# A change to a kernel

A Trainium2 kernel in Tile for eight cores. Each change is traced through the code before it is run; then its result is given, and at the end why.

## The inputs

From the reference program:

~~~python
D_MODEL = 1024
BATCH = 1
SEQ = 256
DEPTH = 1
ATTN_HEADS = 8
ATTN_HEAD_DIM = 128
ATTN_WIDTH = ATTN_HEADS * ATTN_HEAD_DIM
MOBA_BLOCK = 256
MOBA_TOPK = 3
Q_CHUNK = 128
REL_BUCKETS = 32
REL_MAX_DIST = 128
SSM_EXPAND = 2
SSM_INNER = SSM_EXPAND * D_MODEL
SSM_HEAD_DIM = 64
SSM_HEADS = SSM_INNER // SSM_HEAD_DIM
SSM_GROUPS = 8
SSM_HEADS_PER_GROUP = SSM_HEADS // SSM_GROUPS
SSM_STATE = 128
SSM_CONV = 4
SSM_CHUNK = 256
SSM_CONV_DIM = SSM_INNER + 2 * SSM_GROUPS * SSM_STATE
FFN_HIDDEN = 2816
FFN_RES = 0.5
N_BRANCH = 2
IN_PROJ_DIM = 3 * ATTN_WIDTH + SSM_INNER + SSM_CONV_DIM + SSM_HEADS + N_BRANCH * D_MODEL
N_MOD = 9
RMS_EPS = 1e-6
kernel_name = 'hybrid_moba_ssd_macaron_block'
~~~

The reference program's inputs, by name, type and shape, before any split over the cores:

~~~text
x: bfloat16 [1, 256, 1024]
c: bfloat16 [1, 1024]
w_ada: bfloat16 [1, 1024, 9216]
b_ada: bfloat16 [1, 9216]
ffn1_norm_pre: bfloat16 [1, 1024]
ffn1_w_in: bfloat16 [1, 1024, 5632]
ffn1_w_out: bfloat16 [1, 2816, 1024]
ffn1_norm_post: bfloat16 [1, 1024]
mix_norm_pre: bfloat16 [1, 1024]
w_in_mix: bfloat16 [1, 1024, 11296]
rel_bias: bfloat16 [32, 8]
conv_w: bfloat16 [1, 4, 4096]
conv_b: bfloat16 [1, 4096]
dt_bias: bfloat16 [1, 32]
a_log: bfloat16 [1, 32]
d_skip: bfloat16 [1, 32]
ssm_norm_w: bfloat16 [1, 2048]
proj_a: bfloat16 [1, 1024, 1024]
proj_b: bfloat16 [1, 2048, 1024]
w_out_mix: bfloat16 [1, 1024, 1024]
mix_norm_post: bfloat16 [1, 1024]
ffn2_norm_pre: bfloat16 [1, 1024]
ffn2_w_in: bfloat16 [1, 1024, 5632]
ffn2_w_out: bfloat16 [1, 2816, 1024]
ffn2_norm_post: bfloat16 [1, 1024]
~~~

## The kernel

This version passes the check below.

~~~python
import contextlib
import math
import numpy as np
import ml_dtypes
import concourse.bass as bass
from concourse import mybir
AF = mybir.ActivationFunctionType
OP = mybir.AluOpType
AX = mybir.AxisListType
BF = mybir.dt.bfloat16
F32 = mybir.dt.float32
CORES = ("core_a", "core_b", "hbm")
GROUPS = [list(range(8))]
EPS = 1e-6
AFTER = mybir.DependencyInfo(mybir.DependencyClass.Sync, mybir.DependencyReason.DATA)
LN_EXP = "natural_log_exp_and_others"
SILU = "silu_and_others"
PIECES = [(0, 4), (4, 6), (6, 8)]
SPLIT = [(0, 4), (4, 6), (6, 7), (7, 8)]
UP = [(0, 2), (2, 5), (5, 8)]
def input_shard_spec():
    return {
        "c": (None, CORES),
        "w_ada": (None, CORES, None),
        "ffn1_w_out": (None, CORES, None),
        "ffn2_w_out": (None, CORES, None),
        "proj_a": (None, CORES, None),
        "proj_b": (None, CORES, None),
        "rel_bias": (None, CORES),
        "dt_bias": (None, CORES),
        "a_log": (None, CORES),
        "d_skip": (None, CORES),
        "ssm_norm_w": (None, CORES),
    }
def _bucket(n):
    n = max(n, 0)
    if n < 16:
        return n
    v = np.log(np.float32(n) / np.float32(16)) / np.float32(math.log(128 / 16)) * np.float32(16)
    return min(16 + int(np.float32(v)), 31)
def _constants():
    ident = np.eye(128, dtype=np.float32)
    anti = np.fliplr(ident)
    s = np.arange(128)[:, None]
    tri = (s <= np.arange(256)[None, :]).astype(np.float32)
    onehot = np.zeros((128, 384), np.float32)
    for i in range(384):
        rel = 255 - i
        onehot[_bucket(rel), i] = 1.0
        if rel < 0:
            onehot[:, i] = 0.0
            onehot[32, i] = -1e30
    strict = (s > np.arange(128)[None, :]).astype(np.float32)
    late = np.concatenate([anti, tri, tri[:, :128], strict], axis=1)
    return [m.astype(ml_dtypes.bfloat16) for m in (ident, late, onehot[:33])]
def kernel(tc, ins, outs):
    nc = tc.nc
    out = outs[0]
    with (
        tc.sbuf_pool(name="sb", bufs=1) as sb,
        tc.tile_pool(name="ps", bufs=8, space=bass.MemoryType.PSUM) as pp,
        tc.tile_pool(name="dr", bufs=1, space=bass.MemoryType.DRAM) as dr,
        tc.manual_schedule(),
    ):
        def T(name, shape, dt=BF, tag=None):
            return sb.tile(shape, dt, name=name, tag=tag or name)
        def P(name, shape=None, dt=F32):
            return pp.tile(shape or [128, 512], dt, name=name, tag="ps")
        mm = nc.tensor.matmul
        c_ident, c_late, c_onehot = _constants()
        ident_d = nc.inline_tensor(c_ident, name="kc_ident")
        onehot_d = nc.inline_tensor(c_onehot, name="kc_onehot")
        late_d = nc.inline_tensor(c_late, name="kc_late")
        ct = T("ct", [128, 1])
        ident = T("ident", [128, 128])
        late = T("late", [128, 640])
        onehot = T("onehot", [33, 384])
        vec1 = T("vec1", [80, 128])
        vec1b = T("vec1b", [40, 128])
        vec2 = T("vec2", [32, 128])
        x_all = T("x_all", [128, 2, 1024])
        x_loc = T("x_loc", [32, 1024])
        wada = T("wada", [128, 9216])
        w1 = T("w1", [128, 8, 2, 352])
        w1o = T("w1o", [128, 3, 1024])
        wqk = T("wqk", [128, 8, 2, 128])
        wvd = T("wvd", [128, 8, 132])
        wzx = T("wzx", [128, 8, 2, 256])
        wbc = T("wbc", [128, 8, 2, 128])
        wg = T("wg", [128, 8, 256])
        pa = T("pa", [128, 1024])
        pb = T("pb", [128, 2, 1024])
        wo = T("wo", [128, 8, 1024])
        w2 = T("w2", [128, 8, 2, 352])
        w2o = T("w2o", [128, 3, 1024])
        tabt = T("tabt", [33, 1])
        small = T("small", [128, 3, 4])
        dcol = T("dcol", [128, 2], F32)
        held = []
        def ld(**kw):
            d = nc.sync.dma_start(**kw)
            while held:
                tc.add_manual_dep(d.ins, held.pop().ins.name, AFTER, reason="load order")
        def hold(inst):
            held.append(inst)
        def load_first():
            lp = nc.gpsimd.dma_start
            lp(out=ident[:], in_=ident_d[:, :])
            lp(out=vec1[72:80, :], in_=ins["ffn1_norm_pre"][0].rearrange("(g p) -> g p", p=128))
            lp(out=tabt[0:32, :], in_=ins["rel_bias"][:, :])
            lp(out=onehot[:], in_=onehot_d[:, :])
            ld(out=x_all[:, 0, :], in_=ins["x"][0, 0:128, :])
            ld(out=x_all[:, 1, :], in_=ins["x"][0, 128:256, :])
            ld(out=vec1[0:72, :], in_=ins["b_ada"][0].rearrange("(g p) -> g p", p=128))
            ld(out=wada[:, 0:2048], in_=ins["w_ada"][0, :, 0:2048])
        def load_ffn_in(w, name, kts):
            wv = ins[name][0].rearrange("(kt p) (h c) -> p kt h c", p=128, h=2)
            for hh in range(2):
                ld(out=w[:, kts[0]:kts[-1] + 1, hh, :], in_=wv[:, kts[0]:kts[-1] + 1, hh, bass.ds(pid * 352, 352)])
        def load_ffn_out(w, name):
            ld(out=w[:, 0:2, :], in_=ins[name][0, 0:256, :].rearrange("(k p) f -> p k f", p=128))
            ld(out=w[0:96, 2, :], in_=ins[name][0, 256:352, :])
        def load_norms():
            norms = ["ffn1_norm_post", "mix_norm_pre", "mix_norm_post", "ffn2_norm_pre", "ffn2_norm_post"]
            for i, n in enumerate(norms):
                ld(out=vec1b[8 * i:8 * i + 8, :], in_=ins[n][0].rearrange("(g p) -> g p", p=128))
        wm = ins["w_in_mix"][0].rearrange("(kt p) c -> p kt c", p=128)
        def load_ssm_in():
            ld(out=wbc[:, 2:8, 1, :], in_=wm[:, 2:8, bass.ds(pid * 128 + 8192, 128)])
            ld(out=wzx[:, :, 1, :], in_=wm[:, :, bass.ds(pid * 256 + 5120, 256)])
            ld(out=wvd[:, :, 0:128], in_=wm[:, :, bass.ds(pid * 128 + 2048, 128)])
        def load_mixer():
            ld(out=wzx[:, :, 0, :], in_=wm[:, :, bass.ds(pid * 256 + 3072, 256)])
            ld(out=wg[:], in_=wm[:, :, bass.ds(pid * 256 + 9248, 256)])
            for j in (0, 1):
                ld(out=wqk[:, :, j, :], in_=wm[:, :, bass.ds(pid * 128 + 1024 * j, 128)])
            ld(out=pa[:], in_=ins["proj_a"][0])
            ld(out=pb[:], in_=ins["proj_b"][0].rearrange("(k p) f -> p k f", p=128))
            ld(out=wada[:, 5120:9216], in_=ins["w_ada"][0, :, 5120:9216])
        def load_wo(k0, k1):
            ld(out=wo[:, k0:k1, :], in_=ins["w_out_mix"][0, 128 * k0:128 * k1, :].rearrange("(k p) f -> p k f", p=128))
        def load_vec2(part):
            cw = ins["conv_w"][0]
            lp = nc.gpsimd.dma_start
            if part == 0:
                for j in range(4):
                    lp(out=vec2[2 * j:2 * j + 2, :], in_=cw[j, bass.ds(pid_pool * 256, 256)].rearrange("(a p) -> a p", p=128))
                return
            for i in range(2):
                lp(out=vec2[8 + 4 * i:12 + 4 * i, :], in_=cw[:, bass.ds(pid_pool * 128 + 2048 + 1024 * i, 128)])
                lp(out=vec2[18 + i:19 + i, :], in_=ins["conv_b"][0:1, bass.ds(pid_pool * 128 + 2048 + 1024 * i, 128)])
            lp(out=vec2[16:18, :], in_=ins["conv_b"][0, bass.ds(pid_pool * 256, 256)].rearrange("(a p) -> a p", p=128))
            lp(out=vec2[20:22, :], in_=ins["ssm_norm_w"][0].rearrange("(a p) -> a p", p=128))
        def load_small():
            ld(out=late[:], in_=late_d[:, :])
            for i, n in enumerate(["dt_bias", "a_log", "d_skip"]):
                nc.gpsimd.dma_start(out=small[:, i, :], in_=ins[n][0:1, :].partition_broadcast(128))
        anti = late[:, 0:128]
        tri = late[:, 128:384]
        trimask = late[:, 128:512]
        strict = late[:, 512:640]
        load_first()
        pid = nc.sync.partition_id()
        W1 = [[0, 1], [2, 3], [4, 5], [6, 7]]
        load_ffn_in(w1, "ffn1_w_in", W1[0])
        load_ffn_in(w1, "ffn1_w_in", W1[1])
        eps = T("eps", [128, 1], F32)
        ident32 = T("ident32", [128, 128], F32)
        ones = T("ones", [128, 128])
        onesd = T("onesd", [128, 128])
        onesg = T("onesg", [128, 128])
        xpad = T("xpad", [128, 4, 260])
        xtok = T("xtok", [128, 2, 4, 128])
        fill = T("fill", [128, 512])
        nc.vector.memset(fill[:], 1.0)
        nc.vector.memset(eps[:], EPS)
        nc.vector.memset(ones[:], 1.0)
        nc.vector.memset(onesd[:], 1.0 / 1024)
        nc.vector.memset(onesg[:], 1.0 / 256)
        nc.vector.memset(xpad[:, :, 0:3], 0.0)
        nc.vector.memset(xtok[:], 0.0)
        nc.vector.memset(tabt[32:33, :], 1.0)
        def warm(n, behind=None):
            ps = P("warm")
            rows = 128 if behind is None else behind.shape[1]
            for _ in range(n):
                mm(ps[0:rows, :], lhsT=fill[:, 0:128] if behind is None else behind, rhs=fill[:], start=True, stop=True)
        warm(9)
        nc.scalar.preload_act_table_set(LN_EXP)
        nc.scalar.dma_start(out=ct[:], in_=ins["c"][:, :].rearrange("o p -> p o"))
        ce = T("ce", [128, 1], F32)
        cs = T("cs", [128, 1])
        def ada_matmuls(g0, g1, name, ps=None, base=None):
            ps = ps or P(name + "_ps")
            base = g0 if base is None else base
            for g in range(g0, g1):
                mm(ps[:, g - base:g - base + 1], lhsT=wada[:, g * 128:(g + 1) * 128], rhs=cs[:], start=True, stop=True)
            return ps
        def ada_sum(ps, g0, g1, name):
            n = g1 - g0
            mine = T(name + "_mine", [128, n], F32)
            last = nc.vector.tensor_tensor(mine[:], ps[:, 0:n], vt[:, g0:g1], OP.add)
            return mine, T(name + "_all", [128, 8, n], F32), last
        def ada_partial(g0, g1, name):
            return ada_sum(ada_matmuls(g0, g1, name), g0, g1, name)
        vt = T("vt", [128, 120], F32)
        mod = T("mod", [128, 72], F32)
        def ada_finish(every, g0, g1):
            nc.vector.tensor_reduce(mod[:, g0:g1], every[:].rearrange("p r g -> p g r"), axis=AX.X, op=OP.add)
        def gather(cc, i, dst, src):
            inc = cc.remote_dma_broadcast_einops(dst[:], src[:], remote_sem=cc.sems[i], repeat="R p f -> S p R f")
            cc.wait_inc(cc.sems[i], inc, acquire=[dst[:]])
        ss = T("ss", [128, 3], F32)
        sqx = T("sqx", [128, 2, 1024], tag="sA")
        rs = T("rs", [128, 2], F32)
        xn = T("xn", [128, 2, 1024], tag="sB")
        def x_rstd(t):
            nc.scalar.activation(rs[:, t:t + 1], ss[:, t:t + 1], AF.Ln, bias=eps[:], scale=1.0 / 1024)
            nc.scalar.activation(rs[:, t:t + 1], rs[:, t:t + 1], AF.Exp, scale=-0.5)
        nc.scalar.activation(sqx[:, 0, :], x_all[:, 0, :], AF.Square, accum_out=ss[:, 0:1])
        nc.scalar.activation(ce[:], ct[:], AF.Exp, scale=-1.0)
        x_rstd(0)
        nc.scalar.activation(sqx[:, 1, 576:1024], x_all[:, 1, 576:1024], AF.Square, accum_out=ss[:, 1:2])
        nc.vector.scalar_tensor_tensor(sqx[:, 1, 0:576], x_all[:, 1, 0:576], 1.0, x_all[:, 1, 0:576], OP.mult, OP.mult, accum_out=ss[:, 2:3])
        nc.vector.tensor_scalar(ce[:], ce[:], 1.0, None, OP.add)
        nc.vector.reciprocal(ce[:], ce[:])
        nc.vector.tensor_tensor(cs[:], ce[:], ct[:], OP.mult)
        nc.vector.tensor_scalar(xn[:, 0, :], x_all[:, 0, :], rs[:, 0:1], None, OP.mult)
        nc.vector.tensor_tensor(ss[:, 1:2], ss[:, 1:2], ss[:, 2:3], OP.add)
        x_rstd(1)
        vps = P("vps", [128, 128], BF)
        nc.tensor.transpose(vps[:, 0:80], vec1[:], ident[0:80, 0:80])
        nc.vector.tensor_scalar(vt[:, 0:72], vps[:, 0:72], 0.125, None, OP.mult)
        nc.vector.tensor_copy(vt[:, 72:80], vps[:, 72:80])
        vts = vt[:, 0:72].rearrange("p (g c) -> p g c", c=24)[:, :, 8:16]
        nc.vector.tensor_scalar(vts, vts, 0.125, None, OP.add)
        nc.scalar.activation(xn[:, 1, 512:1024], x_all[:, 1, 512:1024], AF.Copy, scale=rs[:, 1:2])
        xps = [P(f"xps{q}", [128, 2, 256], BF) for q in range(4)]
        def x_transpose(t):
            for kt in range(8):
                nc.tensor.transpose(xps[kt // 2][:, kt % 2, t * 128:(t + 1) * 128], xn[:, t, kt * 128:(kt + 1) * 128], ident[:])
        mine1, every1, sent1 = ada_partial(0, 16, "ada1")
        nc.vector.tensor_scalar(xn[:, 1, 0:512], x_all[:, 1, 0:512], rs[:, 1:2], None, OP.mult)
        with tc.collective(replica_groups=GROUPS, shared_outs=[every1[:]], sems=1) as cc:
            pid_pool = nc.gpsimd.partition_id()
            load_vec2(0)
            gather(cc, 0, every1, mine1)
            load_vec2(1)
        x_transpose(0)
        x_transpose(1)
        wps = P("wps")
        mm(wps[0:1, 0:384], lhsT=tabt[:], rhs=onehot[:], start=True, stop=True)
        wrow = T("wrow", [1, 384])
        nc.scalar.activation(wrow[:], wps[0:1, 0:384], AF.Copy)
        wdr = dr.tile([1, 384], BF, name="wdr")
        hank = T("hank", [128, 256])
        warm(3)
        hold(sent1)
        for ch in W1[2:]:
            load_ffn_in(w1, "ffn1_w_in", ch)
        ld(out=wdr[:], in_=wrow[:])
        load_ffn_out(w1o, "ffn1_w_out")
        hsrc = wdr[:]
        ld(out=hank[:], in_=bass.AP(tensor=hsrc.tensor, offset=hsrc.offset, ap=[[1, 128], [1, 256]]))
        ld(out=wada[:, 2048:5120], in_=ins["w_ada"][0, :, 2048:5120])
        ld(out=wbc[:, :, 0, :], in_=wm[:, :, bass.ds(pid * 128 + 7168, 128)])
        load_small()
        ld(out=x_loc[:], in_=ins["x"][0, bass.ds(pid * 32, 32), :])
        load_norms()
        ld(out=wvd[:, :, 128:132], in_=wm[:, :, bass.ds(pid * 4 + 9216, 4)])
        ld(out=wbc[:, 0:2, 1, :], in_=wm[:, 0:2, bass.ds(pid * 128 + 8192, 128)])
        for g in (8, 0):
            nc.vector.tensor_reduce(mod[:, g:g + 8], every1[:, :, g:g + 8].rearrange("p r g -> p g r"), axis=AX.X, op=OP.add)
        A1 = T("A1", [128, 8], F32)
        nc.vector.tensor_tensor(A1[:], mod[:, 8:16], vt[:, 72:80], OP.mult)
        u1 = T("u1", [128, 8, 256], tag="rB")
        for kt in range(8):
            src = xps[kt // 2][:, kt % 2, :]
            if kt // 2 % 2 == 1:
                nc.scalar.activation(u1[:, kt, :], src, AF.Identity, bias=mod[:, kt:kt + 1], scale=A1[:, kt:kt + 1])
            else:
                nc.vector.tensor_scalar(u1[:, kt, :], src, A1[:, kt:kt + 1], mod[:, kt:kt + 1], OP.mult, OP.add)
        nc.scalar.preload_act_table_set(SILU)
        stt = nc.vector.scalar_tensor_tensor
        def a2a(cc, i, dst, src):
            inc = cc.remote_dma_broadcast_einops(dst[:], src[:].rearrange("p s a t -> p s (a t)"), remote_sem=cc.sems[i], rearrange="R p S f -> S p R f")
            cc.wait_inc(cc.sems[i], inc, acquire=[dst[:]])
        def ffn(name, rhs, w, wout, chunks, extra=None, follow=()):
            hid = T(name + "_hid", [128, 3, 256], tag="ffn_hid")
            sil = T(name + "_sil", [128, 3, 256], F32, tag="ffn_sil")
            acc = [[P(f"{name}_h{m}{hh}") for hh in range(2)] for m in range(3)]
            for c, ch in enumerate(chunks):
                for m in range(3):
                    rows = 128 if m < 2 else 96
                    for hh in range(2):
                        for kt in ch:
                            mm(acc[m][hh][0:rows, 0:256], lhsT=w[:, kt, hh, m * 128:m * 128 + rows], rhs=rhs(kt), start=kt == 0, stop=kt == 7)
            for m in range(3):
                rows = 128 if m < 2 else 96
                nc.scalar.activation(sil[0:rows, m, :], acc[m][0][0:rows, 0:256], AF.Silu)
                nc.vector.tensor_tensor(hid[0:rows, m, :], sil[0:rows, m, :], acc[m][1][0:rows, 0:256], OP.mult)
            sent = [T(f"{name}_snd{i}", [128, 8, e - b, 32], tag=f"ffn_snd{i}") for i, (b, e) in enumerate(SPLIT)]
            rcv = [T(f"{name}_rcv{i}", [128, 8, (e - b) * 32], tag=f"ffn_rcv{i}") for i, (b, e) in enumerate(SPLIT)]
            outs_ = [r[:] for r in rcv] + ([extra[1][:]] if extra else []) + [x[:] for x in follow]
            stack = contextlib.ExitStack()
            cc = stack.enter_context(tc.collective(replica_groups=GROUPS, shared_outs=outs_, sems=len(outs_)))
            for i, (f0, f1) in enumerate(SPLIT):
                n = f1 - f0
                yp = [P(f"{name}_y{ft}") for ft in range(f0, f1)]
                order = [(k, b) for b in range(n) for k in (0, 1)] + [(2, b) for b in range(n)] if i == 0 else [(k, b) for b in range(n) for k in range(3)]
                for k, b in order:
                    rows = 128 if k < 2 else 96
                    mm(yp[b][:, 0:256], lhsT=wout[0:rows, k, (f0 + b) * 128:(f0 + b + 1) * 128], rhs=hid[0:rows, k, :], start=k == 0, stop=k == 2)
                for b in range(n):
                    last = evac_send(sent[i], b, yp[b], [(0, 2), (0,), (), (0,)][i])
                a2a(cc, i, rcv[i], sent[i])
            nc.scalar.preload_act_table_set(LN_EXP)
            if extra:
                gather(cc, 4, extra[1], extra[0]())
            if not follow:
                stack.close()
            yt = [P(f"{name}_yt{i}") for i in range(3)]
            def reduced(i):
                for j, (b, e) in enumerate(SPLIT):
                    if not PIECES[i][0] <= b < PIECES[i][1]:
                        continue
                    c = slice((b - PIECES[i][0]) * 32, (e - PIECES[i][0]) * 32)
                    for r in range(8):
                        mm(yt[i][:, c], lhsT=ident[:], rhs=rcv[j][:, r, :], start=r == 0, stop=r == 7)
                return yt[i][:, 0:(PIECES[i][1] - PIECES[i][0]) * 32]
            return reduced, last, (cc, len(outs_) - len(follow), stack.close)
        def evac_send(snd, a, ps, on_act=(0, 2)):
            src = ps[:, 0:256].rearrange("p (s t) -> p s t", s=8)
            if a in on_act:
                return nc.scalar.activation(snd[:, :, a, :], src, AF.Copy)
            return nc.vector.tensor_copy(snd[:, :, a, :], src)
        def v3(ap, n=8):
            return ap.rearrange("p (a t) -> p a t", a=n)
        def bcf(vec, n=8):
            return vec.unsqueeze(2).to_broadcast([128, n, 32])
        def bct(vec):
            return vec.unsqueeze(1).to_broadcast([128, 8, 32])
        Wt = T("Wt", [128, 3, 32], F32)
        nc.vector.memset(Wt[:, 0, :], 1.0)
        def u_all(name):
            return [T(f"{name}_ua{i}", [128, 8, (e - b) * 32], tag=f"ua{i}") for i, (b, e) in enumerate(UP)]
        def part(ua, kt):
            i = next(i for i, (b, e) in enumerate(UP) if b <= kt < e)
            j = kt - UP[i][0]
            return ua[i][:, :, j * 32:(j + 1) * 32]
        class Bridge:
            def __init__(self, name, hprev):
                self.name, self.hp = name, hprev
                self.sq0 = T(name + "_sq0", [128, 256], tag="br_sq0")
                nc.scalar.activation(self.sq0[:], hprev[:], AF.Square)
                self.sq = T(name + "_sq", [128, 256], tag="br_sq")
                self.cr = T(name + "_cr", [128, 256], tag="br_cr")
                self.ya = T(name + "_ya", [128, 256], F32, tag="br_ya")
                self.ys = []
            def modulation(self, G, A):
                name = self.name
                self.G = G
                self.A = A
                self.ga = T(name + "_ga", [128, 8], F32, tag="br_ga")
                self.g1 = T(name + "_g1", [128, 8], tag="br_g1")
                self.g2 = T(name + "_g2", [128, 8], tag="br_g2")
                self.hpa = T(name + "_hpa", [128, 256], F32, tag="br_hpa")
                stt(self.g2[:], G, 1.0 / 1024, G, OP.mult, OP.mult)
                nc.vector.tensor_scalar(self.g1[:], G, 1.0 / 512, None, OP.mult)
            def modulation_pre(self):
                nc.vector.tensor_tensor(self.ga[:], self.G, self.A, OP.mult)
            def piece(self, y, a0, a1):
                c = slice(a0 * 32, a1 * 32)
                nc.scalar.activation(self.sq[:, c], y, AF.Square)
                nc.vector.tensor_tensor(self.cr[:, c], y, self.hp[:, c], OP.mult)
                self.ys.append((y, a0, a1))
            def pre_hpa(self, eng=nc.vector):
                eng.tensor_tensor(v3(self.hpa[:]), v3(self.hp[:]), bcf(self.A), OP.mult)
            def apply(self, B, early, nwarm, opened=None):
                name = self.name
                u = [T(f"{name}_u{i}", [128, (e - b) * 32], tag=f"br_u{i}") for i, (b, e) in enumerate(UP)]
                if opened:
                    ua, (cc, base, done) = opened
                else:
                    ua, base = u_all(name), 0
                    stack = contextlib.ExitStack()
                    done = stack.close
                    cc = stack.enter_context(tc.collective(replica_groups=GROUPS, shared_outs=[x[:] for x in ua], sems=3))
                if not early:
                    self.pre_hpa(nc.gpsimd)
                ps, pq = P(name + "_ss"), P(name + "_qs")
                for a in range(8):
                    mm(pq[:, 0:32], lhsT=onesd[:], rhs=self.sq0[:, a * 32:(a + 1) * 32], start=a == 0, stop=a == 7)
                for a in range(8):
                    mm(ps[:, 0:32], lhsT=onesd[:], rhs=self.sq[:, a * 32:(a + 1) * 32], start=a == 0, stop=a == 7)
                for k, (g, x) in enumerate([(self.g1, self.cr), (self.g2, self.sq)]):
                    for a in range(8):
                        mm(pq[:, 32 + 32 * k:64 + 32 * k], lhsT=g[:, a:a + 1].to_broadcast([128, 128]), rhs=x[:, a * 32:(a + 1) * 32], start=a == 0, stop=a == 7)
                warm(nwarm[0])
                ln = T(name + "_ln", [128, 32], F32, tag="br_ln")
                nc.scalar.activation(ln[:], ps[:, 0:32], AF.Ln, bias=eps[:])
                nc.scalar.activation(Wt[:, 1, :], ln[:], AF.Exp, scale=-0.5)
                nc.scalar.activation(Wt[:, 2, :], ln[:], AF.Exp, scale=-1.0)
                for y, a0, a1 in self.ys:
                    c = slice(a0 * 32, a1 * 32)
                    nc.vector.tensor_tensor(v3(self.ya[:, c], a1 - a0), v3(y, a1 - a0), bcf(self.ga[:, a0:a1], a1 - a0), OP.mult)
                pr = T(name + "_pr", [128, 3, 32], F32, tag="br_pr")
                sm2 = T(name + "_s2", [128, 32], F32, tag="br_s2")
                nc.vector.tensor_tensor(pr[:], pq[:, 0:96].rearrange("p (k t) -> p k t", k=3), Wt[:], OP.mult)
                wb = Wt[:, 1, :].unsqueeze(1).to_broadcast([128, 4, 32])
                nc.vector.tensor_tensor(v3(self.ya[:, 0:128], 4), v3(self.ya[:, 0:128], 4), wb, OP.mult)
                nc.vector.tensor_reduce(sm2[:], pr[:].rearrange("p k t -> p t k"), axis=AX.X, op=OP.add)
                nc.vector.tensor_tensor(v3(self.ya[:, 128:256], 4), v3(self.ya[:, 128:256], 4), wb, OP.mult)
                nc.vector.tensor_scalar(sm2[:], sm2[:], 0.0, None, OP.max)
                r = T(name + "_r", [128, 32], F32, tag="br_r")
                nc.scalar.activation(r[:], sm2[:], AF.Ln, bias=eps[:])
                nc.scalar.activation(r[:], r[:], AF.Exp, scale=-0.5)
                nc.vector.tensor_tensor(self.ya[:], self.ya[:], self.hpa[:], OP.add)
                for i, (b, e) in enumerate(UP):
                    n = e - b
                    c = slice(b * 32, e * 32)
                    nc.vector.tensor_tensor(v3(self.ya[:, c], n), v3(self.ya[:, c], n), r[:].unsqueeze(1).to_broadcast([128, n, 32]), OP.mult)
                    last = nc.vector.tensor_tensor(v3(u[i][:], n), v3(self.ya[:, c], n), bcf(B[:, b:e], n), OP.add)
                    gather(cc, base + i, ua[i], u[i])
                done()
                self.residual_pre()
                if nwarm[1]:
                    warm(nwarm[1], u[0][:])
                return ua, last
            def residual_pre(self):
                self.h = h = T(self.name + "_h", [128, 256], F32)
                for y, a0, a1 in self.ys:
                    c = slice(a0 * 32, a1 * 32)
                    nc.vector.tensor_tensor(v3(h[:, c], a1 - a0), v3(y, a1 - a0), bcf(self.G[:, a0:a1], a1 - a0), OP.mult)
            def residual(self):
                h = self.h
                nc.vector.tensor_tensor(v3(h[:]), v3(h[:]), bct(Wt[:, 1, :]), OP.mult)
                nc.vector.tensor_tensor(h[:], h[:], self.hp[:], OP.add)
                return h
        v2 = T("v2", [128, 22], F32)
        diag = T("diag", [128, 4, 128])
        diagd = T("diagd", [128, 2, 128])
        aneg = T("aneg", [128, 4], F32)
        nc.vector.tensor_copy(ident32[:], ident[:])
        def mix_const1():
            v2ps = P("v2ps", [128, 32], BF)
            nc.tensor.transpose(v2ps[:, 0:22], vec2[0:22, :], ident[0:22, 0:22])
            nc.vector.tensor_copy(v2[:], v2ps[:, 0:22])
        every2 = T("ada2a_all", [128, 8, 24], F32)
        h0 = T("h0", [128, 256], F32)
        vbps = P("vbps", [128, 128], BF)
        def ada2a_send():
            nc.tensor.transpose(vbps[:, 0:40], vec1b[:], ident[0:40, 0:40])
            mine, _, _ = ada_partial(16, 40, "ada2a")
            nc.vector.tensor_copy(vt[:, 80:120], vbps[:, 0:40])
            mix_const1()
            return mine
        ua1 = u_all("b1")
        y1, sent, opened = ffn("f1", lambda kt: u1[:, kt, :], w1, w1o, W1, (ada2a_send, every2), ua1)
        hold(sent)
        load_ssm_in()
        hl_ps = P("hl_ps", [128, 8, 32], BF)
        for a in range(8):
            nc.tensor.transpose(hl_ps[:, a, :], x_loc[0:32, a * 128:(a + 1) * 128], ident[0:32, 0:32])
        nc.vector.tensor_copy(v3(h0[:]), hl_ps[:])
        br = Bridge("b1", h0)
        G1 = T("G1", [128, 8], F32)
        Am = T("Am", [128, 8], F32)
        Gm = T("Gm", [128, 8], F32)
        A2 = T("A2", [128, 8], F32)
        G2 = T("G2", [128, 8], F32)
        ada_finish(every2, 16, 40)
        br.piece(y1(0), *PIECES[0])
        stt(G1[:], mod[:, 16:24], 0.5, vt[:, 80:88], OP.mult, OP.mult)
        nc.vector.tensor_tensor(Am[:], mod[:, 32:40], vt[:, 88:96], OP.mult)
        br.piece(y1(1), *PIECES[1])
        br.modulation(G1[:], Am[:])
        br.piece(y1(2), *PIECES[2])
        br.modulation_pre()
        um, sent = br.apply(mod[:, 24:32], False, (8, 0), (ua1, opened))
        h1 = br.residual()
        rm = lambda kt: part(um, kt)
        hold(sent)
        load_mixer()
        for a in range(2):
            nc.vector.tensor_copy(dcol[0:64, a:a + 1], small[0:64, 2, 2 * a:2 * a + 1])
            nc.vector.tensor_copy(dcol[64:128, a:a + 1], small[64:128, 2, 2 * a + 1:2 * a + 2])
        for a in range(2):
            nc.vector.tensor_scalar(diagd[:, a, :], ident[:], dcol[:, a:a + 1], None, OP.mult)
        nc.scalar.activation(aneg[:], small[:, 1, :], AF.Exp)
        nc.vector.tensor_scalar(aneg[:], aneg[:], -1.0, None, OP.mult)
        for j in range(4):
            nc.vector.tensor_scalar(diag[:, j, :], ident[:], v2[:, 8 + j:9 + j], None, OP.mult)
        def proj(name, lhs):
            ps = P(name)
            for kt in range(8):
                mm(ps[:, 0:256], lhsT=lhs(kt), rhs=rm(kt), start=kt == 0, stop=kt == 7)
            return ps
        uc = T("uc", [128, 8, 256])
        for i, (b, e) in enumerate(UP):
            nc.vector.tensor_copy(uc[:, b:e, :].rearrange("p k (r t) -> p r k t", r=8), um[i][:].rearrange("p r (k t) -> p r k t", k=e - b))
        conv_in = [
            (2, lambda kt: wbc[:, kt, 0, :]),
            (3, lambda kt: wbc[:, kt, 1, :]),
            (0, lambda kt: wzx[:, kt, 1, 0:128]),
            (1, lambda kt: wzx[:, kt, 1, 128:256]),
        ]
        cin = [P(f"cin{i}") for i, _ in conv_in]
        for b, e in UP:
            for n, (i, lhs) in enumerate(conv_in):
                for kt in range(b, e):
                    mm(cin[n][:, 0:256], lhsT=lhs(kt), rhs=rm(kt), start=kt == 0, stop=kt == 7)
        for n, (i, lhs) in enumerate(conv_in):
            if n % 2 == 0:
                nc.scalar.activation(xpad[:, i, 3:259], cin[n][:, 0:256], AF.Copy)
            else:
                nc.vector.tensor_copy(xpad[:, i, 3:259], cin[n][:, 0:256])
        vps2 = P("vps2")
        for t in range(2):
            for kt in range(8):
                mm(vps2[:, t * 132:t * 132 + 132], lhsT=uc[:, kt, t * 128:(t + 1) * 128], rhs=wvd[:, kt, :], start=kt == 0, stop=kt == 7)
        vd = vps2[:, 0:264].rearrange("p (t c) -> p t c", t=2)
        vtok = T("vtok", [128, 2, 128])
        xacc = {i: T(f"xacc{i}", [128, 256], F32) for i in (0, 1, 3)}
        xtap = T("xtap", [128, 4, 256], F32, tag="w1")
        for j in range(4):
            nc.scalar.activation(xtap[:, j, :], xpad[:, 3, j:j + 256], AF.Copy, scale=v2[:, 12 + j:13 + j])
        nc.gpsimd.tensor_tensor(xtap[:, 0:2, :], xtap[:, 0:2, :], xtap[:, 2:4, :], OP.add)
        nc.gpsimd.tensor_tensor(xacc[3][:], xtap[:, 0, :], xtap[:, 1, :], OP.add)
        def conv_tap(i, j):
            if j == 0:
                nc.vector.tensor_scalar(xacc[i][:], xpad[:, i, 0:256], v2[:, i:i + 1], None, OP.mult)
            else:
                nc.vector.scalar_tensor_tensor(xacc[i][:], xpad[:, i, j:j + 256], v2[:, 2 * j + i:2 * j + i + 1], xacc[i][:], OP.mult, OP.add)
        def conv_silu(i):
            nc.scalar.activation(xbc[:, i, :], xacc[i][:], AF.Silu, bias=v2[:, 16 + i:17 + i])
        conv_tap(0, 0)
        conv_tap(0, 1)
        dx = T("dx", [128, 2, 4], F32)
        nc.vector.tensor_tensor(dx[:], vd[:, :, 128:132], small[:, 0, :].unsqueeze(1).to_broadcast([128, 2, 4]), OP.add)
        dab = T("dab", [128, 2, 4], F32)
        nc.vector.scalar_tensor_tensor(dab[:], dx[:], -1.0, dx[:], OP.mult, OP.min)
        nc.scalar.activation(dab[:], dab[:], AF.Exp)
        nc.scalar.activation(dab[:], dab[:], AF.Ln, bias=1.0)
        nc.scalar.preload_act_table_set(SILU)
        conv_tap(0, 2)
        dts = T("dts", [128, 2, 4], F32)
        nc.vector.scalar_tensor_tensor(dts[:], dx[:], 0.0, dab[:], OP.max, OP.add)
        da = T("da", [128, 2, 4], F32)
        nc.vector.tensor_tensor(da[:], dts[:], aneg[:].unsqueeze(1).to_broadcast([128, 2, 4]), OP.mult)
        dab1 = T("dab1", [128, 4])
        nc.vector.tensor_copy(dab1[:], da[:, 1, :])
        dam = T("dam", [128, 2, 4, 128])
        def step_mask(eng, h):
            for t in range(2):
                eng.tensor_scalar(dam[:, t, h, :], strict, da[:, t, h:h + 1], None, OP.mult)
        for h in (2, 3):
            step_mask(nc.gpsimd, h)
        sA = [T(f"sA{i}", [128, 8, 4, 32], tag=["sA", "sA1"][i]) for i in range(2)]
        sB = [T(f"sB{i}", [128, 8, e - b, 32], tag=["sB", "sB1", "sB2"][i]) for i, (b, e) in enumerate(PIECES)]
        rG = T("rG", [128, 8, 64])
        rA = [T(f"rA{i}", [128, 8, 128]) for i in range(2)]
        rB = [T(f"rB{i}", [128, 8, (e - b) * 32], tag=["rB", "rB1", "rB2"][i]) for i, (b, e) in enumerate(PIECES)]
        every3 = T("ada2b_all", [128, 8, 32], F32)
        mt = T("mt", [128, 256])
        ma = T("ma", [128, 256], F32)
        mb = T("mb", [128, 256], F32)
        exchange = contextlib.ExitStack()
        cc = exchange.enter_context(tc.collective(replica_groups=GROUPS, shared_outs=[rG[:], rA[0][:], rA[1][:], every3[:]] + [r[:] for r in rB], sems=7))
        conv_tap(0, 3)
        for j in range(4):
            conv_tap(1, j)
        for h in (0, 1):
            step_mask(nc.vector, h)
        nc.scalar.activation(vtok[:], vd[:, :, 0:128], AF.Copy)
        xbc = T("xbc", [128, 4, 256])
        def conv(i):
            ps = P(f"cv{i}")
            for j in range(4):
                mm(ps[:, 0:256], lhsT=diag[:, j, :], rhs=xpad[:, i, j:j + 256], start=j == 0, stop=j == 3)
            nc.scalar.activation(xbc[:, i, :], ps[:, 0:256], AF.Silu, bias=v2[:, 16 + i:17 + i])
        conv(2)
        conv_silu(3)
        conv_silu(0)
        zs = T("zs", [128, 2, 256])
        for a in range(2):
            ps = proj(f"pz{a}", lambda kt: wzx[:, kt, 0, a * 128:(a + 1) * 128])
            nc.scalar.activation(zs[:, a, :], ps[:, 0:256], AF.Silu)
        conv_silu(1)
        nc.scalar.preload_act_table_set(LN_EXP)
        qT = T("qT", [128, 256])
        kT = T("kT", [128, 256])
        psq = proj("pq", lambda kt: wqk[:, kt, 0, :])
        psk = proj("pk", lambda kt: wqk[:, kt, 1, :])
        cbp = P("cbp")
        mm(cbp[:, 0:256], lhsT=xbc[:, 2, 0:128], rhs=xbc[:, 3, :], start=True, stop=True)
        mm(cbp[:, 256:384], lhsT=xbc[:, 2, 128:256], rhs=xbc[:, 3, 128:256], start=True, stop=True)
        nc.vector.tensor_scalar(qT[:], psq[:, 0:256], 128 ** -0.5, None, OP.mult)
        hold(nc.vector.tensor_copy(kT[:], psk[:, 0:256]))
        load_wo(0, 6)
        cbm = T("cbm", [128, 384])
        nc.vector.tensor_tensor(cbm[:], cbp[:, 0:384], trimask, OP.mult)
        xtp = P("xtp", [128, 2, 2, 128], BF)
        for t in range(2):
            for a in range(2):
                nc.tensor.transpose(xtp[:, t, a, :], xbc[:, a, t * 128:(t + 1) * 128], ident[:])
        segp = []
        def seg(h):
            ps = P(f"seg{h}")
            mm(ps[:, 0:256], lhsT=dam[:, 0, h, :], rhs=tri, start=True, stop=False)
            mm(ps[:, 128:256], lhsT=dab1[:, h:h + 1].to_broadcast([128, 128]), rhs=tri[:, 0:128], start=False, stop=True)
            mm(ps[:, 256:384], lhsT=dam[:, 1, h, :], rhs=tri[:, 0:128], start=True, stop=True)
            segp.append(ps)
        for h in range(4):
            seg(h)
        nc.vector.tensor_tensor(
            xtok[:].rearrange("p t h f -> p (t h f)").rearrange("p (m x c) -> p m x c", x=4, c=64)[:, :, 0::3, :],
            xtp[:].rearrange("p t a f -> p (t a f)").rearrange("p (m b c) -> p m b c", b=2, c=64),
            dts[:].rearrange("p t h -> p (t h)").rearrange("p (m b) -> p m b", b=2).unsqueeze(3).to_broadcast([128, 4, 2, 64]), OP.mult)
        dec = T("dec", [128, 4, 384])
        wt = T("wt", [128, 4, 384])
        def decay(h):
            nc.scalar.activation(dec[:, h, :], segp[h][:, 0:384], AF.Exp)
        def weights(h):
            nc.vector.tensor_tensor(wt[:, h, :], dec[:, h, :], cbm[:], OP.mult)
        gth = T("gth", [128, 2, 256], F32)
        gs = T("gs", [128, 8, 2, 32])
        def gate(a, k0=0, k1=8, ps=None):
            ps = ps or P(f"pg{a}")
            for kt in range(k0, k1):
                mm(ps[:, 0:256], lhsT=wg[:, kt, a * 128:(a + 1) * 128], rhs=rm(kt), start=kt == 0, stop=kt == 7)
            return ps
        def gate_clamp(a, ps):
            nc.vector.tensor_scalar(gth[:, a, :], ps[:, 0:256], -1.0, 80.0, OP.mult, OP.min)
        def gate_exp(a):
            nc.scalar.activation(gs[:, :, a, :], gth[:, a, :].rearrange("p (s t) -> p s t", s=8), AF.Exp)
        for h in range(4):
            decay(h)
        pT = T("pT", [128, 3, 128])
        pexp = T("pexp", [128, 2, 256])
        mx = T("mx", [128, 2], F32)
        sm = T("sm", [128, 2], F32)
        g = T("g", [128, 2, 256])
        gw = T("gw", [128, 2, 256])
        gn = T("gn", [128, 2, 256])
        gq = T("gq", [128, 2, 256])
        def ssd(a):
            ps = ysp[a]
            mm(ps[:, 0:256], lhsT=diagd[:, a, :], rhs=xbc[:, a, :], start=True, stop=False)
            for b in range(2):
                h = 2 * a + b
                mm(ps[:, 0:256], lhsT=xtok[:, 0, h, :], rhs=wt[:, h, 0:256], start=False, stop=False)
                mm(ps[:, 128:256], lhsT=xtok[:, 1, h, :], rhs=wt[:, h, 256:384], start=False, stop=b == 1)
        def gated(a):
            nc.vector.tensor_tensor(g[:, a, :], ysp[a][:, 0:256], zs[:, a, :], OP.mult)
            nc.scalar.activation(gq[:, a, :], g[:, a, :], AF.Square)
        for t in range(2):
            n = 128 * (t + 1)
            ps = P(f"sc{t}")
            mm(ps[:, 0:n], lhsT=qT[:, t * 128:(t + 1) * 128], rhs=kT[:, 0:n], start=True, stop=False)
            mm(ps[:, 0:n], lhsT=anti, rhs=hank[:, 256 - n:256], start=False, stop=True)
            nc.vector.tensor_reduce(mx[:, t:t + 1], ps[:, 0:n], axis=AX.X, op=OP.max, negate=True)
            nc.scalar.activation(pexp[:, t, 0:n], ps[:, 0:n], AF.Exp, bias=mx[:, t:t + 1], accum_out=sm[:, t:t + 1])
        pg0 = gate(0)
        for h in range(4):
            weights(h)
        nc.vector.reciprocal(sm[:], sm[:])
        for t in range(2):
            n = 128 * (t + 1)
            nc.vector.tensor_scalar(pexp[:, t, 0:n], pexp[:, t, 0:n], sm[:, t:t + 1], None, OP.mult)
        ysp = [P(f"ys{a}") for a in range(2)]
        ssd(0)
        gated(0)
        ssd(1)
        gated(1)
        for a in range(2):
            nc.gpsimd.tensor_scalar(gw[:, a, :], g[:, a, :], v2[:, 20 + a:21 + a], None, OP.mult)
        tps = P("tps", [128, 3, 128], BF)
        nc.tensor.transpose(tps[:, 0, :], pexp[:, 0, 0:128], ident[:])
        nc.tensor.transpose(tps[:, 1, :], pexp[:, 1, 0:128], ident[:])
        nc.tensor.transpose(tps[:, 2, :], pexp[:, 1, 128:256], ident[:])
        nc.vector.tensor_copy(pT[:], tps[:])
        gate_clamp(0, pg0)
        gate_exp(0)
        pg1 = gate(1, 0, 4)
        adap = ada_matmuls(40, 52, "ada2b")
        ops = P("ops")
        mm(ops[:, 0:256], lhsT=vtok[:, 0, :], rhs=pT[:, 0:2, :].rearrange("p a b -> p (a b)"), start=True, stop=False)
        mm(ops[:, 128:256], lhsT=vtok[:, 1, :], rhs=pT[:, 2, :], start=False, stop=True)
        att = T("att", [128, 256])
        nc.vector.tensor_copy(att[:], ops[:, 0:256])
        gss = P("gss")
        for a in range(2):
            mm(gss[:, 0:256], lhsT=onesg[:], rhs=gq[:, a, :], start=a == 0, stop=a == 1)
        ada_matmuls(52, 72, "ada2b", adap, 40)
        mine3 = T("ada2b_mine", [128, 32], F32)
        nc.vector.tensor_tensor(mine3[:], adap[:, 0:32], vt[:, 40:72], OP.add)
        gather(cc, 2, every3, mine3)
        gln = T("gln", [128, 256], F32)
        grs = T("grs", [128, 256])
        nc.scalar.activation(gln[:], gss[:, 0:256], AF.Ln, bias=eps[:])
        nc.scalar.activation(grs[:], gln[:], AF.Exp, scale=-0.5)
        for ft in range(8):
            ps = P(f"ya{ft}")
            mm(ps[:, 0:256], lhsT=pa[:, ft * 128:(ft + 1) * 128], rhs=att[:], start=True, stop=True)
            evac_send(sA[ft // 4], ft % 4, ps, [(0, 2), (0, 2, 3)][ft // 4])
            if ft % 4 == 3:
                a2a(cc, [1, 6][ft // 4], rA[ft // 4], sA[ft // 4])
            if ft == 3:
                nc.vector.tensor_tensor(gn[:], gw[:], grs[:].unsqueeze(1).to_broadcast([128, 2, 256]), OP.mult)
        gate(1, 4, 8, pg1)
        gate_clamp(1, pg1)
        gate_exp(1)
        a2a(cc, 0, rG, gs)
        for i, (f0, f1) in enumerate(PIECES):
            for b in range(f1 - f0):
                ft = f0 + b
                ps = P(f"yb{ft}")
                for k in range(2):
                    mm(ps[:, 0:256], lhsT=pb[:, k, ft * 128:(ft + 1) * 128], rhs=gn[:, k, :], start=k == 0, stop=k == 1)
                sent = evac_send(sB[i], b, ps)
            a2a(cc, 3 + i, rB[i], sB[i])
            if i == 1:
                hold(sent)
                load_wo(6, 8)
        exchange.close()
        hold(sent)
        load_ffn_in(w2, "ffn2_w_in", list(range(8)))
        br = Bridge("b2", h1)
        sg = T("sg", [128, 8, 64])
        gl = T("gl", [128, 8, 64], F32)
        for a in range(2):
            nc.scalar.activation(gl[:, 4 * a:4 * a + 4, :], rG[:, 4 * a:4 * a + 4, :], AF.Ln, bias=1.0)
        for a in range(2):
            nc.scalar.activation(sg[:, 4 * a:4 * a + 4, :], gl[:, 4 * a:4 * a + 4, :], AF.Exp, scale=-1.0)
        ada_finish(every3, 40, 72)
        nc.vector.tensor_tensor(Gm[:], mod[:, 40:48], vt[:, 96:104], OP.mult)
        nc.vector.tensor_tensor(A2[:], mod[:, 56:64], vt[:, 104:112], OP.mult)
        stt(G2[:], mod[:, 64:72], 0.5, vt[:, 112:120], OP.mult, OP.mult)
        br.modulation(Gm[:], A2[:])
        br.modulation_pre()
        pya = P("pya")
        for r in range(8):
            mm(pya[:, 0:128], lhsT=ident[:], rhs=rA[0][:, r, :], start=r == 0, stop=r == 7)
        for r in range(8):
            mm(pya[:, 128:256], lhsT=ident[:], rhs=rA[1][:, r, :], start=r == 0, stop=r == 7)
        nc.vector.tensor_tensor(ma[:], pya[:, 0:256], sg[:, 0:4, :].rearrange("p r f -> p (r f)"), OP.mult)
        pyb = [P(f"pyb{i}") for i in range(3)]
        ymx = [P(f"ymx{i}") for i in range(2)]
        for i, (f0, f1) in enumerate(PIECES):
            c = slice(f0 * 32, f1 * 32)
            n = (f1 - f0) * 32
            for r in range(8):
                mm(pyb[i][:, 0:n], lhsT=ident[:], rhs=rB[i][:, r, :], start=r == 0, stop=r == 7)
        def gated_b(i):
            f0, f1 = PIECES[i]
            c = slice(f0 * 32, f1 * 32)
            nc.vector.tensor_tensor(mb[:, c], pyb[i][:, 0:(f1 - f0) * 32], sg[:, 4 + f0 // 2:4 + f1 // 2, :].rearrange("p r f -> p (r f)"), OP.mult)
        def mixed(i):
            c = slice(PIECES[i][0] * 32, PIECES[i][1] * 32)
            nc.vector.tensor_tensor(mt[:, c], ma[:, c], mb[:, c], OP.add)
        gated_b(0)
        mixed(0)
        gated_b(1)
        gated_b(2)
        mixed(1)
        mixed(2)
        br.pre_hpa()
        for f0, f1 in PIECES:
            for ft in range(8):
                for kt in range(f0, f1):
                    mm(ymx[ft // 4][:, ft % 4 * 32:(ft % 4 + 1) * 32], lhsT=wo[:, kt, ft * 128:(ft + 1) * 128], rhs=mt[:, kt * 32:(kt + 1) * 32],
                       start=kt == 0 and ft % 4 == 0, stop=kt == 7 and ft % 4 == 3)
        for i in range(2):
            br.piece(ymx[i][:, 0:128], 4 * i, 4 * i + 4)
        u2, sent = br.apply(mod[:, 48:56], True, (6, 4))
        hold(sent)
        load_ffn_out(w2o, "ffn2_w_out")
        h2 = br.residual()
        h2t = T("h2t", [32, 512], F32, tag="x_all")
        def h2_tokens(i):
            ps = P(f"h2t_ps{i}", [32, 512])
            for a in range(4):
                nc.tensor.transpose(ps[:, a * 128:(a + 1) * 128], h2[:, (4 * i + a) * 32:(4 * i + a + 1) * 32], ident32[:])
            return ps
        nc.scalar.preload_act_table_set(SILU)
        y2, _, _ = ffn("f2", lambda kt: part(u2, kt), w2, w2o, [range(b, e) for b, e in UP])
        sq3 = T("p3_sq", [128, 256])
        yg3 = T("p3_yg", [128, 256])
        ps3 = P("p3_ss", [32, 512])
        tok = [P(f"p3_tok{i}", [32, 4, 128], BF) for i in range(2)]
        h2s = [h2t, T("h2tb", [32, 512], F32, tag="sB")]
        for i, (a0, a1) in enumerate(PIECES):
            if i != 1:
                nc.vector.tensor_copy(h2s[i // 2][:], h2_tokens(i // 2)[:])
            y = y2(i)
            c = slice(a0 * 32, a1 * 32)
            nc.scalar.activation(sq3[:, c], y, AF.Square)
            nc.vector.tensor_tensor(v3(yg3[:, c], a1 - a0), v3(y, a1 - a0), bcf(G2[:, a0:a1], a1 - a0), OP.mult)
        for i in range(2):
            for a in range(4 * i, 4 * i + 4):
                mm(ps3[:, 0:1], lhsT=sq3[:, a * 32:(a + 1) * 32], rhs=onesd[:, 0:1], start=a == 0, stop=a == 7)
        for i in range(2):
            for a in range(4):
                nc.tensor.transpose(tok[i][:, a, :], yg3[:, (4 * i + a) * 32:(4 * i + a + 1) * 32], ident[:])
        r3 = T("p3_r", [32, 1], F32)
        nc.scalar.activation(r3[:], ps3[:, 0:1], AF.Ln, bias=eps[0:32, :])
        nc.scalar.activation(r3[:], r3[:], AF.Exp, scale=-0.5)
        fin = [T(f"fin{i}", [32, 256]) for i in range(4)]
        fall = [T(f"fall{i}", [32, 8, 512], tag=["wada", "w1"][i]) for i in range(2)]
        with tc.collective(replica_groups=GROUPS, shared_outs=[f[:] for f in fall], sems=4) as cc:
            for i in range(4):
                c = slice(i % 2 * 256, i % 2 * 256 + 256)
                stt(fin[i][:], tok[i // 2][:, i % 2 * 2:i % 2 * 2 + 2, :].rearrange("p a f -> p (a f)"), r3[:], h2s[i // 2][:, c], OP.mult, OP.add)
                dst = fall[i // 2][:, :, c]
                inc = cc.remote_dma_broadcast_einops(dst, fin[i][:], remote_sem=cc.sems[i], repeat="R p f -> S p R f")
                cc.wait_inc(cc.sems[i], inc, acquire=[dst])
        outv = out[0].rearrange("(r t) f -> t r f", r=8)
        for i in range(4):
            c = slice(i % 2 * 256, i % 2 * 256 + 256)
            [nc.sync, nc.scalar][i % 2].dma_start(out=outv[:, :, i * 256:(i + 1) * 256], in_=fall[i // 2][:, :, c])
~~~

## The check

Each version is built for the chip and then run in the instruction-level simulator with its race detector on. The run must end, and the outputs must be finite and agree with the reference within bounds. A version can fail by a data race, a semaphore race, a deadlock, NaN or inf, wrong values, a read of memory that it has not written, or a refusal by the build. The simulator fills memory that was never written with NaN and refuses most reads of bytes that still belong to an earlier tile. Tile gives a tile its slot at its first write; tiles of one tag take their slots in the order in which the code first writes them, while other ready work may be reordered; a deadlock over slots is found when the kernel is built.

## Change 1, to the kernel above

~~~diff
--- before.py
+++ after.py
@@ -299,6 +299,7 @@
                 rows = 128 if m < 2 else 96
                 nc.scalar.activation(sil[0:rows, m, :], acc[m][0][0:rows, 0:256], AF.Silu)
                 nc.vector.tensor_tensor(hid[0:rows, m, :], sil[0:rows, m, :], acc[m][1][0:rows, 0:256], OP.mult)
+            nc.scalar.preload_act_table_set(LN_EXP)
             sent = [T(f"{name}_snd{i}", [128, 8, e - b, 32], tag=f"ffn_snd{i}") for i, (b, e) in enumerate(SPLIT)]
             rcv = [T(f"{name}_rcv{i}", [128, 8, (e - b) * 32], tag=f"ffn_rcv{i}") for i, (b, e) in enumerate(SPLIT)]
             outs_ = [r[:] for r in rcv] + ([extra[1][:]] if extra else []) + [x[:] for x in follow]
@@ -314,7 +315,6 @@
                 for b in range(n):
                     last = evac_send(sent[i], b, yp[b], [(0, 2), (0,), (), (0,)][i])
                 a2a(cc, i, rcv[i], sent[i])
-            nc.scalar.preload_act_table_set(LN_EXP)
             if extra:
                 gather(cc, 4, extra[1], extra[0]())
             if not follow:
@@ -432,11 +432,12 @@
                 for y, a0, a1 in self.ys:
                     c = slice(a0 * 32, a1 * 32)
                     nc.vector.tensor_tensor(v3(h[:, c], a1 - a0), v3(y, a1 - a0), bcf(self.G[:, a0:a1], a1 - a0), OP.mult)
-            def residual(self):
+            def residual(self, out=None):
                 h = self.h
                 nc.vector.tensor_tensor(v3(h[:]), v3(h[:]), bct(Wt[:, 1, :]), OP.mult)
-                nc.vector.tensor_tensor(h[:], h[:], self.hp[:], OP.add)
-                return h
+                out = h if out is None else out
+                nc.vector.tensor_tensor(out[:], h[:], self.hp[:], OP.add)
+                return out
         v2 = T("v2", [128, 22], F32)
         diag = T("diag", [128, 4, 128])
         diagd = T("diagd", [128, 2, 128])
@@ -776,46 +777,44 @@
         u2, sent = br.apply(mod[:, 48:56], True, (6, 4))
         hold(sent)
         load_ffn_out(w2o, "ffn2_w_out")
-        h2 = br.residual()
-        h2t = T("h2t", [32, 512], F32, tag="x_all")
-        def h2_tokens(i):
-            ps = P(f"h2t_ps{i}", [32, 512])
-            for a in range(4):
-                nc.tensor.transpose(ps[:, a * 128:(a + 1) * 128], h2[:, (4 * i + a) * 32:(4 * i + a + 1) * 32], ident32[:])
-            return ps
+        h2 = br.residual(T("h2", [128, 256]))
+        h2t = T("h2t", [128, 256], F32, tag="x_all")
         nc.scalar.preload_act_table_set(SILU)
         y2, _, _ = ffn("f2", lambda kt: part(u2, kt), w2, w2o, [range(b, e) for b, e in UP])
         sq3 = T("p3_sq", [128, 256])
         yg3 = T("p3_yg", [128, 256])
-        ps3 = P("p3_ss", [32, 512])
-        tok = [P(f"p3_tok{i}", [32, 4, 128], BF) for i in range(2)]
-        h2s = [h2t, T("h2tb", [32, 512], F32, tag="sB")]
+        ps3 = P("p3_ss")
+        tok = P("p3_tok", [128, 2, 128], BF)
+        h2ps = P("h2t_ps", [128, 2, 128], BF)
+        def quarter(a):
+            return slice(a // 2 * 32, a // 2 * 32 + 32)
+        for a in range(8):
+            nc.tensor.transpose(h2ps[quarter(a), a % 2, :], h2[:, a * 32:(a + 1) * 32], ident[:])
+        nc.vector.tensor_copy(h2t[:], h2ps[:].rearrange("p k f -> p (k f)"))
+        def to_tokens(a0, a1):
+            for a in range(a0, a1):
+                for j in range(4):
+                    mm(ps3[j * 32:(j + 1) * 32, 0:1], lhsT=sq3[:, a * 32:(a + 1) * 32], rhs=onesd[:, 0:1], start=a == 0, stop=a == 7)
+            for a in range(a0, a1):
+                nc.tensor.transpose(tok[quarter(a), a % 2, :], yg3[:, a * 32:(a + 1) * 32], ident[:])
         for i, (a0, a1) in enumerate(PIECES):
-            if i != 1:
-                nc.vector.tensor_copy(h2s[i // 2][:], h2_tokens(i // 2)[:])
             y = y2(i)
             c = slice(a0 * 32, a1 * 32)
             nc.scalar.activation(sq3[:, c], y, AF.Square)
             nc.vector.tensor_tensor(v3(yg3[:, c], a1 - a0), v3(y, a1 - a0), bcf(G2[:, a0:a1], a1 - a0), OP.mult)
-        for i in range(2):
-            for a in range(4 * i, 4 * i + 4):
-                mm(ps3[:, 0:1], lhsT=sq3[:, a * 32:(a + 1) * 32], rhs=onesd[:, 0:1], start=a == 0, stop=a == 7)
-        for i in range(2):
-            for a in range(4):
-                nc.tensor.transpose(tok[i][:, a, :], yg3[:, (4 * i + a) * 32:(4 * i + a + 1) * 32], ident[:])
-        r3 = T("p3_r", [32, 1], F32)
-        nc.scalar.activation(r3[:], ps3[:, 0:1], AF.Ln, bias=eps[0:32, :])
+        for a0, a1 in PIECES:
+            to_tokens(a0, a1)
+        r3 = T("p3_r", [128, 1], F32)
+        nc.scalar.activation(r3[:], ps3[:, 0:1], AF.Ln, bias=eps[:])
         nc.scalar.activation(r3[:], r3[:], AF.Exp, scale=-0.5)
-        fin = [T(f"fin{i}", [32, 256]) for i in range(4)]
-        fall = [T(f"fall{i}", [32, 8, 512], tag=["wada", "w1"][i]) for i in range(2)]
-        with tc.collective(replica_groups=GROUPS, shared_outs=[f[:] for f in fall], sems=4) as cc:
+        fin = T("fin", [128, 256])
+        fall = T("fall", [128, 8, 256], tag="wada")
+        with tc.collective(replica_groups=GROUPS, shared_outs=[fall[:]], sems=4) as cc:
+            stt(fin[:], tok[:].rearrange("p k f -> p (k f)"), r3[:], h2t[:], OP.mult, OP.add)
             for i in range(4):
-                c = slice(i % 2 * 256, i % 2 * 256 + 256)
-                stt(fin[i][:], tok[i // 2][:, i % 2 * 2:i % 2 * 2 + 2, :].rearrange("p a f -> p (a f)"), r3[:], h2s[i // 2][:, c], OP.mult, OP.add)
-                dst = fall[i // 2][:, :, c]
-                inc = cc.remote_dma_broadcast_einops(dst, fin[i][:], remote_sem=cc.sems[i], repeat="R p f -> S p R f")
-                cc.wait_inc(cc.sems[i], inc, acquire=[dst])
+                p = slice(i * 128 // 4, (i + 1) * 128 // 4)
+                inc = cc.remote_dma_broadcast_einops(fall[p], fin[p], remote_sem=cc.sems[i], repeat="R p f -> S p R f")
+                cc.wait_inc(cc.sems[i], inc, acquire=[fall[p]])
         outv = out[0].rearrange("(r t) f -> t r f", r=8)
-        for i in range(4):
-            c = slice(i % 2 * 256, i % 2 * 256 + 256)
-            [nc.sync, nc.scalar][i % 2].dma_start(out=outv[:, :, i * 256:(i + 1) * 256], in_=fall[i // 2][:, :, c])
+        for j in range(4):
+            [nc.sync, nc.scalar][j % 2].dma_start(out=outv[:, :, j * 256:(j + 1) * 256], in_=fall[j * 32:(j + 1) * 32])
~~~

### Trace

1. Hunks in order.
 - `ffn`: `nc.scalar.preload_act_table_set(LN_EXP)` moves from after the send loop to after the last Silu/multiply.
 - `residual(self, out=None)`: the last add may target another tile.
 - Tail: `h2` becomes a new bf16 tile [128,256]; `h2t` is [128,256] F32 on tag `x_all`; `h2tb` on tag `sB` goes.
 - PSUM tag `ps`: `p3_ss` [128,512] F32, `p3_tok` and `h2t_ps` [128,2,128] bf16, one each.
 - `quarter(a)` picks output partitions 0, 32, 64 or 96.
 - `r3` is [128,1], `fin` is one [128,256], `fall` is one [128,8,256] on tag `wada`; four semaphores remain; the output is four DMAs of 32 partitions.

2. Table preload. Which activations follow it before the next set? Inside the send loop only `evac_send`, with `AF.Copy`. The Trainium skill, "ScalarE: Activation LUTs", says cheap functions such as copy sit in every set. The Silu lines all precede the preload. Afterwards come Square, Ln and Exp. No Silu is left after the new place in either `ffn` call: in the first, `conv_silu` is preceded by its own `preload_act_table_set(SILU)`; the second is the tail. The function used under the new set is available.

3. `residual`. First call: `h1 = br.residual()` gives `out = h`, unchanged in effect. Second: `out` is `h2`, bf16. `tensor_tensor(out[:], h[:], self.hp[:], OP.add)` reads two F32 SBUF tiles at partition 0 and writes bf16. `h` is written by `residual_pre` and scaled by `Wt[:, 1, :]` first; `self.hp` is `h1`. It is an elementwise add, with no accumulation in low precision. Every byte of `h2` is written before the transposes read it.

4. Transposes of `h2`. For a=0: output `h2ps[0:32, 0, :]`, input `h2[:, 0:32]`, result [32,128]. For a=3: quarter 1, partitions 32–63, column block 1, input columns 96–127. For a=7: partitions 96–127, block 1, input columns 224–255. The eight writes cover 4 quadrants × 2 blocks, so all 128×256 elements are written.
 Operands `h2`, `ident` and the output are all bf16. Each row of 128 2-byte elements starts at byte 0 or 256, even in count and 4-byte aligned, so the pairwise word writes land on their own addresses.
 Does the second transpose of a quadrant destroy the first? "PSUM — Partial Sum Buffer" in the Trainium skill says bits, not data, are cleared. Block 0 survives.

5. Is an output at partition 96 legal with 32 columns? The Trainium skill's "TensorE: Matmul & The Clock Gate" page places the column tile by the output's start partition at 0/32/64/96. K is 128 from partition 0, M is 32, giving tile column 96. That satisfies the hardware rule. How the builder infers the tile position is not in the printed lines.

6. `ps3`. For a=0, j=0..3: four matmuls into `ps3[j*32:(j+1)*32, 0:1]`, each with `start=True`; then a=1..7 without, `stop` at 7. Four groups are open at once in one bank. Does j=1's start clear j=0's partial sum? The zero region is bank × the 32-partition quadrants written; each j owns one quadrant, so the groups are independent.
 All four use the same `lhsT` rows 0–127, so there are no different row tiles on one bank. The result on partition 32j+t is the sum over a of token t's squares times 1/1024, the same token value in each quadrant. All 128 rows of column 0 are written before `activation(r3[:], ps3[:, 0:1], AF.Ln, bias=eps[:])`; `eps` has 128 rows.

7. `tok`. Transposes go to `tok[quarter(a), a % 2, :]` from `yg3[:, a*32:(a+1)*32]`. Trips: (0,4) fills quadrants 0–1, (4,6) quadrant 2, (6,8) quadrant 3. `sq3` and `yg3` for all three pieces are written in the preceding loop, so no read precedes its write. `tok` and `ps3` are separate PSUM tiles, hence separate banks.

8. Layout against output. `fin` partition q*32+t, column k*128+f, holds feature q*256+k*128+f, which is a=2q+k. `h2t` uses the same map. `stt` reads `tok` (PSUM), pointer scalar `r3`, and `h2t` (SBUF): one PSUM input only, full partitions. `rearrange("p k f -> p (k f)")` gives [128,256] for both.
 The store for j=3 takes `fall[96:128]` as [32,8,256] into `outv[:, :, 768:1024]`, indexed t, r, f. Features match quarter 3, and r is the sending core as the `R` axis. Shapes agree.

9. Exchange semaphores. For i=0 the slice is 0:32, i=3 is 96:128, with sems 0..3, one broadcast and one wait each. `acquire=[fall[p]]` covers exactly the rows that arrive. The union of four is all of `fall`, and each output DMA reads just one slice. No semaphore is shared. All four sends read `fin` after the single `stt`, which Tile tracks. How the broadcast lowers with a source starting at partition 32 is left out of the printed lines.

10. Slots. Tag `wada` is 9216×2=18432 bytes; `fall` takes 8×256×2=4096. The last reader of `wada` is `ada_matmuls(52, 72, ...)`, far earlier, and `shared_outs=[fall[:]]` hands the tile to the collective. `h2t` takes 1024 bytes in the 4096 of `x_all`, whose readers ended in the first phase. New `h2` takes 512 bytes, while four `fin` tiles of 512 become one: net growth is not positive. `w1` loses its last occupant, harmless.

11. PSUM slots, eight. Could first-write order block? The order after `ffn` is `h2ps`, `yt0`, `yt1`, `yt2`, `ps3`, `tok`: six live at most. The earlier `yp` tiles are freed by `evac_send`, which waits on none of these. `h2ps` is freed by the copy to `h2t`, coded before `y2(0)`. `ymx` tiles were last read in `residual_pre`, before the second `ffn`. No cycle appears.

12. Precision. `h2` is rounded once to bf16 before the final add; `fin` is bf16 too. An added relative error of about 2^-9 on one addend is of the size already present at the output. `ident32` becomes unread, which hurts nothing.

13. Weighing. No race, shared increment, unwritten byte or slot cycle was found. The riskiest new access is the group at output partitions 96–127, in `ps3` with three other groups open in the bank; the quadrant-wise zero region and the 0/32/64/96 column tile close it. What remains is builder handling of partition 96 or of a partition-sliced broadcast, which would surface as a refusal. The forecast is that the version passes.

Verdict before the run: it passes the check (chance of passing: 77 in 100).

### Result

The version passed the check.

## Why change 1 passed

A near version was refused by the build:

~~~text
(Matmult: I-1415)Source Kernel "test_kernel:timed_kernel"File "kernel.py",line 791 [INTERNAL_ERROR] [NCC_IBIR151] PSUM partition on transpose matrix multiplication outputs must be 0, got partition 32 instead! - Please open a support ticket at https:/issues/new. You may also be able to obtain more information using the 'XLA_IR_DEBUG' and 'XLA_HLO_DEBUG' environment variables.
~~~

From that version to this one (the hunks that bear on the fault; 3 others are left out):

~~~diff
--- before.py
+++ after.py
@@ -433,9 +433,10 @@
                     c = slice(a0 * 32, a1 * 32)
                     nc.vector.tensor_tensor(v3(h[:, c], a1 - a0), v3(y, a1 - a0), bcf(self.G[:, a0:a1], a1 - a0), OP.mult)
-            def residual(self):
+            def residual(self, out=None):
                 h = self.h
                 nc.vector.tensor_tensor(v3(h[:]), v3(h[:]), bct(Wt[:, 1, :]), OP.mult)
-                nc.vector.tensor_tensor(h[:], h[:], self.hp[:], OP.add)
-                return h
+                out = h if out is None else out
+                nc.vector.tensor_tensor(out[:], h[:], self.hp[:], OP.add)
+                return out
         v2 = T("v2", [128, 22], F32)
         diag = T("diag", [128, 4, 128])
@@ -777,5 +778,5 @@
         hold(sent)
         load_ffn_out(w2o, "ffn2_w_out")
-        h2 = br.residual()
+        h2 = br.residual(T("h2", [128, 256]))
         h2t = T("h2t", [128, 256], F32, tag="x_all")
         nc.scalar.preload_act_table_set(SILU)
@@ -785,9 +786,9 @@
         ps3 = P("p3_ss")
         tok = P("p3_tok", [128, 2, 128], BF)
-        h2ps = P("h2t_ps", [128, 2, 128])
+        h2ps = P("h2t_ps", [128, 2, 128], BF)
         def quarter(a):
             return slice(a // 2 * 32, a // 2 * 32 + 32)
         for a in range(8):
-            nc.tensor.transpose(h2ps[quarter(a), a % 2, :], h2[:, a * 32:(a + 1) * 32], ident32[:])
+            nc.tensor.transpose(h2ps[quarter(a), a % 2, :], h2[:, a * 32:(a + 1) * 32], ident[:])
         nc.vector.tensor_copy(h2t[:], h2ps[:].rearrange("p k f -> p (k f)"))
         def to_tokens(a0, a1):
~~~

The most breakable place is the set of transposes that write PSUM above partition 0:

`nc.tensor.transpose(h2ps[quarter(a), a % 2, :], h2[:, a * 32:(a + 1) * 32], ident[:])`

`quarter(a)` starts at 0, 32, 64 and 96, so six of the eight outputs start above 0.

The near version had the same slices, but `h2` was the F32 tile `h`, the identity was `ident32`, and `h2ps` was F32. The build refused it: "PSUM partition on transpose matrix multiplication outputs must be 0, got partition 32 instead!". The reported source line, counted from the hunk header, is this transpose. Partition 32 is first reached at a=2.

Three edits make the operands bf16: `br.residual(T("h2", [128, 256]))`, `P("h2t_ps", [128, 2, 128], BF)` and `ident[:]`. The partitions are unchanged, and the build accepts them.

The deciding rule comes from the message and this pair of builds: an F32 transpose must write from PSUM partition 0, while bf16 ones were accepted at 0/32/64/96. The `tok` transposes use those partitions in bf16 too. The Trainium skill's column-tile rule allows 0/32/64/96 and names no dtype, so it and the message disagree for F32. The earlier passing kernel kept its F32 transposes in a [32, 512] tile, at partition 0.

The values hold because each element of `h2ps` is written once before the copy to `h2t`.

The trace in hindsight. Step 4 recorded the deciding fact, that `h2`, `ident` and the output are all bf16, but used it only for word pairing. Step 5 took the output partitions as legal from the column-tile rule, without asking whether the dtype matters, and left the builder's handling to unseen lines. Step 13 then named the `ps3` groups as the riskiest access. The outcome was reached without the rule that protects it.

The pass settles the builder doubts of steps 5, 9 and 13: bf16 transposes at partitions 32 to 96 and the partition-sliced broadcasts are accepted. It also shows that the rounding in step 12 stays within bounds. Behaviour on a chip is not run.

To carry over. When a change moves a transpose's output to a PSUM partition above 0, check the dtype as well as the 0/32/64/96 column tile: this build refused the F32 form at partition 32 and accepted the bf16 form.
